# Hybrid attention and state-space block with product-key memory layer

A Trainium2 kernel in Tile, and a series of changes to it. Each change is traced through the code, then its result is given.

The kernel normalizes and projects 1024 tokens, runs attention and a chunked state-space scan, merges both, and then applies a memory layer selected by top-16 product keys. Many matmul operands are split into a rounded half and a remainder by `split` or `weights`, and `mm3` accumulates three products in PSUM on TensorE. In the memory layer the first 384 tokens gather their rows through the generator `fetched`, while the other 640 multiply a dense hidden layer by a gate table that is staged through `G_d`. Python emits both streams interleaved: `feed`, `follow`, `hide` and `tick` keep time estimates and step the generators. Tile orders the engines by the tiles they share, and each pool tag has a fixed number of slots.

## The inputs

The reference program's inputs, by name, type and shape:

~~~text
x: float32 [1, 1024, 1024]
c: float32 [1, 1024]
ada_w: float32 [1, 1024, 6144]
ada_b: float32 [1, 6144]
norm1_w: float32 [1, 1024]
w_in: float32 [1, 1024, 5408]
q_gain: float32 [1, 64]
k_gain: float32 [1, 64]
conv_w: float32 [1, 5, 1536]
conv_b: float32 [1, 1536]
dt_bias_f: float32 [1, 16]
dt_bias_b: float32 [1, 16]
a_log_f: float32 [1, 16]
a_log_b: float32 [1, 16]
d_skip: float32 [1, 16]
ssd_norm_w: float32 [1, 1024]
w_attn_up: float32 [1, 512, 1024]
w_ssd_up: float32 [1, 1024, 1024]
w_out: float32 [1, 1024, 1024]
norm2_w: float32 [1, 1024]
peer_w_query: float32 [1, 1024, 2048]
peer_keys1: float32 [1, 8, 128, 128]
peer_keys2: float32 [1, 8, 128, 128]
peer_u: float32 [1, 16384, 1024]
peer_v: float32 [1, 16384, 1024]
final_norm_w: float32 [1024]
~~~

## The kernel

This version passes the check below. Parts that the changes do not touch are left out, as marked.

~~~python
from collections import deque
from contextlib import ExitStack
import numpy as np
import concourse.bass as bass
import concourse.tile as tile
from concourse import mybir
from concourse._compat import with_exitstack
F32 = mybir.dt.float32
FR = mybir.dt.float32r
BF = mybir.dt.bfloat16
I32 = mybir.dt.int32
U32 = mybir.dt.uint32
AF = mybir.ActivationFunctionType
OP = mybir.AluOpType
AX = mybir.AxisListType
PSUM = bass.MemoryType.PSUM
D = 1024
S = 1024
TB = 384
NT = S // 128
NB = -(-TB // 128)
TA = S - TB
TQ = NB * 128
NJ = -(-TA // 512)
W2 = TA // NJ
CUTS = [(0, TQ)] + [(TQ + j * W2, W2) for j in range(NJ)]
EPS = 1e-6
NEG = -3.0e38
EG = 3
NPARK = 88
BSTEP = 3
FSTEP = 2
NROW = 9
VG = 4
ROUTE = 2.5
QUAD = 1.7
TOP = 1.8
QPOOL = 2
RSTEPS = 18
LEAD = 0.0
GTB = 1
PB = 7
NGA = 4
GB = 6
RDVE = 1
HOLD = 8
NAT = 8
DGET = 1.6
DLOAD = 1.6
WR = 3
NW = 1
KEEP = 4
SB = 3
NSTG = 2
WH = 2
WL = 2
VB = 3
M0 = 2
TBLK = max(w for w in range(4, 65, 4) if TA % w == 0)
C_ADAB, C_N1, C_N2, C_FN, C_SN, C_CW, C_CB, C_DS, C_QG, C_KG = 0, 48, 56, 64, 72, 80, 140, 152, 160, 161
N_COLS = 162
K_ID, K_SEL, K_ONE, K_FOLD, N_KA = 0, 128, 640, 768, 832
K_BSEL, K_QSEL, N_KN, K_HSEL, K_U, K_L, K_GT, K_LT, N_KB = 0, 32, 544, 544, 1568, 1696, 1824, 1952, 2080
K_IO, K_I50, N_KR = 0, 128, 178
PARKED = [c for c in range(128) if (c + 1) * NPARK // 128 > c * NPARK // 128]
PAIRS = [(a, b) for a in range(16) for b in range(16) if (a + 1) * (b + 1) <= 16]
LENS = [16 // (a + 1) for a in range(16)]
STARTS = [sum(LENS[:a]) for a in range(16)]
NCAND = len(PAIRS)
# ... lines 70 to 105 left out
def block(ctx, tc, A, out, dbg=None):
    nc = tc.nc
    dbg = dbg or {}
    V, ACT, PE, POOL = nc.vector, nc.scalar, nc.tensor, nc.gpsimd
    RSPLIT = [None, (V, POOL), (V, V)][RDVE]
    def dump(name, i, ap):
        if name in dbg:
            nc.sync.dma_start(dbg[name][i], ap)
    def pool(name, side="left", space=None):
        kw = {"space": space} if space is not None else {"side": side}
        return tc.alloc_tile_pool(name=name, bufs=1, reuse_waits="tile", **kw)
    dram = ctx.enter_context(tc.tile_pool(name="dram", bufs=1, space=bass.MemoryType.DRAM))
    const = ctx.enter_context(tc.tile_pool(name="const", bufs=1))
    ka = const.tile([128, N_KA], F32, name="ka")
    nc.sync.dma_start(ka, A["ka"])
    cols = const.tile([128, N_COLS], F32, name="cols")
    nc.sync.dma_start(cols, A["cols"])
    rows = const.tile([128, 64], F32, name="rows")
    nc.sync.dma_start(rows, A["rows"].to_broadcast([128, 64]))
    mod = const.tile([128, 48], F32, name="mod")
    A1 = const.tile([128, 8], F32, name="A1")
    A2 = const.tile([128, 8], F32, name="A2")
    ident = ka[:, K_ID:K_ID + 128]
    one = ka[:, K_ONE:K_ONE + 128]
    def scratch(shape, name):
        return dram.tile(shape, F32, name=name)
# ... lines 132 to 145 left out
    def f32(t):
        return t.bitcast(F32)
    def v2(ap):
        return ap.rearrange("p (s w) -> p s w", s=2)
    def split(src, hi, lo, eng=None):
        ACT.copy(hi, src)
        (eng or POOL).tensor_tensor(lo, src, f32(hi), op=OP.subtract)
    wp = pool("wp")
    def weights(src, kd, eng=None, late=None):
        hi = wp.tile([128, 8, 128], FR, name="wh", bufs=WH)
        lo = wp.tile([128, 8, 128], FR, name="wl", bufs=WL)
        for k in range(0, kd, 4):
            raw = wp.tile([128, 4, 128], F32, name="wr", bufs=WR)
            nc.sync.dma_start(raw, src[:, k:k + 4])
            if late is None:
                split(raw, hi[:, k:k + 4], lo[:, k:k + 4], eng and eng[k // 4])
                continue
            ACT.copy(hi[:, k:k + 4], raw)
            late.append(lambda k=k, raw=raw: ((eng and eng[k // 4]) or POOL).tensor_tensor(
                lo[:, k:k + 4], raw, f32(hi[:, k:k + 4]), op=OP.subtract))
        return hi, lo
    def mm3(o, w, x, first, last):
        (wh, wl), (xh, xl) = w, x
        PE.matmul(o, lhsT=wh, rhs=xh, start=first, stop=False)
        PE.matmul(o, lhsT=wh, rhs=xl, start=False, stop=False)
        PE.matmul(o, lhsT=wl, rhs=xh, start=False, stop=last)
    def sums(sq, acc, n, first, last, sel=None):
        q = n // 4
        for i in range(4):
            PE.matmul(acc[32 * i:32 * i + 32, :q], lhsT=one[:, 0:32] if sel is None else sel,
                      rhs=sq[:, i * q:(i + 1) * q], start=first, stop=last)
    def rstd(p, acc, n, scale, bufs=1):
        q = n // 4
        t, r, w = (p.tile([128, q], F32, name=f"rstd{i}_{q}", bufs=bufs) for i in range(3))
        V.tensor_scalar(t, acc[:, :q], scale, EPS, op0=OP.mult, op1=OP.add)
        ACT.activation(r, t, AF.Sqrt)
        V.reciprocal(r, r)
        for _ in range(2):
            V.tensor_tensor(w, r, r, op=OP.mult)
            V.scalar_tensor_tensor(w, w, -0.5, t, op0=OP.mult, op1=OP.mult)
            V.scalar_tensor_tensor(r, w, 1.5, r, op0=OP.add, op1=OP.mult)
        return r
    def rbcast(o, rs, n, sel=None):
        q = n // 4
        w = n if n <= 512 else n // 2
        for i in range(4):
            s, at = divmod(i * q, w)
            dst = o[:, s, at:at + q] if n > 512 else o[:, at:at + q]
            PE.matmul(dst, lhsT=(ka[:, K_SEL + 128 * i:K_SEL + 128 * (i + 1)] if sel is None else sel[:, 128 * i:128 * (i + 1)]),
                      rhs=rs, start=True, stop=True, skip_group_check=True)
        return o if n > 512 else o[:, :n]
    psA = pool("psA", space=PSUM)
    def P2():
        return psA.tile([128, 2, 512], F32, name="pa", bufs=3)
    def P1():
        return psA.tile([128, 512], F32, name="pb", bufs=2)
    hp = pool("hp", "right")
    hh = hp.tile([128, 8, S], FR, name="hh")
    hl = hp.tile([128, 8, S], FR, name="hl")
    p0 = pool("p0")
    def ada(i0, i1, new, cs):
        for i in range(i0, i1):
            at = new()
            nc.sync.dma_start(at, A["adaT"][i])
            V.scalar_tensor_tensor(at, at, 1.0, cs, op0=OP.mult, op1=OP.mult, accum_out=mod[:, i:i + 1])
        V.tensor_add(mod[:, i0:i1], mod[:, i0:i1], cols[:, C_ADAB + i0:C_ADAB + i1])
    def condition(cs):
        nc.sync.dma_start(cs, A["cv"].to_broadcast([128, D]))
        ACT.activation(cs, cs, AF.Silu)
        return cs
    def at_tile():
        return p0.tile([128, D], F32, name="at", bufs=NAT)
    done = manual("DVE", "Pool", "Activation")
    cs = condition(p0.tile([128, D], F32, name="cs"))
# ... lines 220 to 225 left out
    xt = p0.tile([128, 8, S], F32, name="xt")
    for m in range(8):
        nc.sync.dma_start(xt[:, m], A["xT"][:, m])
    FIRST = (4, 0, 1)
    acc = P1()
    for m in range(8):
        sq = p0.tile([128, S], F32, name="sq", bufs=2)
        ACT.activation(sq, xt[:, m], AF.Square)
        sums(sq, acc, S, m == 0, m == 7)
    raws = [p0.tile([128, 8, 128], F32, name="w3r", bufs=2) for _ in range(2)]
# ... lines 236 to 239 left out
    for raw in raws:
        W3.append([p0.tile([128, 8, 128], FR, name=n, bufs=2) for n in ("w3h", "w3l")])
        split(raw, *W3[-1])
    rb = p0.tile([128, S], F32, name="rb")
# ... lines 244 to 258 left out
    p0.release()
    def w_in(m, dest):
        wh, wl = weights(A["wi"][m], 8)
        for j in range(2):
            o = dest(j)
            for kd in range(8):
                js = slice(j * 512, (j + 1) * 512)
                mm3(o, (wh[:, kd], wl[:, kd]), (hh[:, kd, js], hl[:, kd, js]), kd == 0, kd == 7)
            yield j, o
    pq = pool("pq", "right")
    qs = [pq.tile([128, S], FR, name=f"qs{h}") for h in range(8)]
    kh = [pq.tile([128, S], FR, name=f"kh{h}") for h in range(2)]
    kl = [pq.tile([128, S], FR, name=f"kl{h}") for h in range(2)]
    vs = pq.tile([128, 8, 2, 2, 64], FR, name="vs")
    pr = pool("pr")
    kb = pr.tile([128, N_KN], F32, name="kb")
    nc.sync.dma_start(kb, A["kb"][:, :N_KN])
    cos = pr.tile([128, S], F32, name="cos")
    sin = pr.tile([128, S], F32, name="sin")
    nc.sync.dma_start(cos, A["rope"][0])
    nc.sync.dma_start(sin, A["rope"][1])
    def raw_tile(m):
        raw = pr.tile([128, S], F32, name="raw", bufs=5)
        o = P2()
        for j, oj in w_in(m, lambda j: o[:, j]):
            ACT.copy(raw[:, j * 512:(j + 1) * 512], oj)
        return raw
    def norms(m, raw):
        sq = pr.tile([128, S], F32, name="sq")
        ACT.activation(sq, raw, AF.Square)
        acc = P1()
        sums(sq, acc, S, True, True, kb[:, K_BSEL:K_BSEL + 32])
        return m, raw, rstd(pr, acc, S, 1.0 / 64, 3)
# ... lines 292 to 298 left out
    def heads(m, raw, r):
        rb = rbcast(P2(), r, S, kb[:, K_QSEL:K_QSEL + 512])
        g = cols[:, C_KG:C_KG + 1] if m == 4 else cols[:, C_QG:C_QG + 1]
        V.scalar_tensor_tensor(v2(raw), v2(raw), g, rb, op0=OP.mult, op1=OP.mult)
        sw = pr.tile([128, S], F32, name="sw")
        V.stream_shuffle(sw, raw, list(range(16, 32)) + list(range(16)))
        POOL.tensor_tensor(raw, raw, cos, op=OP.mult)
        V.tensor_tensor(sw, sw, sin, op=OP.mult)
        V.tensor_tensor(raw, raw, sw, op=OP.add)
        dump("qk", m, raw)
        a, b = raw[0:64], raw[64:128]
        if m < 4:
            e, f = qs[2 * m], qs[2 * m + 1]
            ACT.copy(e[0:64], a)
            V.tensor_tensor(e[64:128], a, f32(e)[0:64], op=OP.subtract)
            ACT.copy(f[64:128], b)
            V.tensor_tensor(f[0:64], b, f32(f)[64:128], op=OP.subtract)
        else:
            for g, src in ((0, a), (1, b)):
                own = f32(kh[g])[g * 64:g * 64 + 64]
                for s in range(2):
                    ACT.copy(kh[g][s * 64:s * 64 + 64], src)
                for s in range(2):
                    V.tensor_tensor(kl[g][s * 64:s * 64 + 64], src, own, op=OP.subtract)
    raws = []
    for m, o in zip(FIRST, O3):
        raw = pr.tile([128, S], F32, name="raw", bufs=5)
        ACT.copy(v2(raw), o)
        raws.append((m, raw))
    raws.append((2, raw_tile(2)))
    ready = [norms(*r) for r in raws[:3]]
    raws.append((3, raw_tile(3)))
    heads(*ready[0])
    heads(*ready[1])
    ready.append(norms(*raws[3]))
    last = raw_tile(5)
    heads(*ready[2])
# ... lines 336 to 344 left out
    dr = drp.tile([32, S], F32, name="dr")
    pc = pool("pc")
    half = pc.tile([128, 12], F32, name="half")
    V.tensor_scalar(half, cols[:, C_CB:C_CB + 12], 0.5, None, op0=OP.mult)
    def conv_tiles():
        for m in (8, 9, 10, 11, 12, 0, 1, 2, 3, 4, 5, 6, 7):
            if m == 12:
                for j, o in w_in(18, lambda j: psB.tile([128, 512], F32, name="w", bufs=1)):
# ... lines 353 to 355 left out
            pad = pc.tile([128, S + 4], F32, name="pad")
            POOL.memset(pad[:, 0:2], 0.0)
            POOL.memset(pad[:, S + 2:S + 4], 0.0)
            for j, o in w_in(6 + m, lambda j: psB.tile([128, 512], F32, name="w", bufs=1)):
                ACT.copy(pad[:, 2 + j * 512:2 + (j + 1) * 512], o)
            cv = pc.tile([128, S], F32, name="cv", bufs=2)
# ... lines 362 to 367 left out
            th = pc.tile([128, S], F32, name="th")
# ... lines 369 to 373 left out
    def probabilities(g, qb):
        for r in range(4):
            h = 4 * g + r
            o = psB.tile([128, 2, 512], F32, name="s", bufs=2)
# ... lines 378 to 381 left out
            st = pt.tile([128, 4], F32, name="st", bufs=6)
            V.tensor_reduce(st[:, 0:1], o, axis=AX.XY, op=OP.max)
            V.tensor_scalar(st[:, 1:2], st[:, 0:1], -0.125, None, op0=OP.mult)
            p = pt.tile([128, S], F32, name="p", bufs=PB)
# ... lines 386 to 389 left out
    def values(g, qb, P):
        oo = psB.tile([128, 512], F32, name="oo")
        def halves_of(sb):
            tp = psB.tile([128, 512], F32, name="tp", bufs=2)
            for r in range(4):
                PE.transpose(tp[:, r * 128:(r + 1) * 128], P[r][:, sb * 128:(sb + 1) * 128], ident)
            th = pt.tile([128, 512], FR, name="th", bufs=2)
            tl = pt.tile([128, 512], FR, name="tl", bufs=2)
# ... lines 398 to 406 left out
        low = pt.tile([64, 512], F32, name="low")
        ACT.copy(low, oo[64:128, :])
        at = pt.tile([128, 2, 128], F32, name="at")
        for s in range(2):
            V.tensor_tensor(at[s * 64:s * 64 + 64], oo.rearrange("p (m s q) -> p s m q", m=2, s=2)[0:64, s],
                            low.rearrange("p (m s q) -> p s m q", m=2, s=2)[:, s], op=OP.add)
        nc.sync.dma_start(att_d[:, 2 * g:2 * g + 2, qb * 128:(qb + 1) * 128], at)
    def gate_tiles():
        for m in range(24 - NGA, 24):
            t = pc.tile([128, S], F32, name="cv", bufs=2)
            for j, o in w_in(19 + m, lambda j: psB.tile([128, 512], F32, name="w", bufs=1)):
                ACT.copy(t[:, j * 512:(j + 1) * 512], o)
            nc.sync.dma_start(g_d[m - 8], t)
            yield
    def columns():
        yield from conv_tiles()
        yield from gate_tiles()
    conv = columns()
    vals = iter(())
    for g in range(2):
        for qb in range(8):
            P = []
# ... lines 429 to 446 left out
    def C2():
        return psC.tile([128, 2, 512], F32, name="pa", bufs=2)
    def C1():
        return psC.tile([128, 512], F32, name="pb", bufs=4 - NW)
    kbp = pool("kbp")
    kb = kbp.tile([128, N_KB], F32, name="kb")
# ... lines 453 to 455 left out
    mr = kbp.tile([128, 2, 128], FR, name="mr")
    dtp = pool("dtp")
    av = dtp.tile([128, 8, 32], F32, name="av")
    avh = dtp.tile([128, 8, 32], FR, name="avh")
    avl = dtp.tile([128, 8, 32], FR, name="avl")
    dt = dtp.tile([128, 8, 32], F32, name="dt")
    dd = dtp.tile([128, 8, 32], F32, name="dd")
    tot = dtp.tile([128, 8, 32], F32, name="tot")
    ysum = dtp.tile([128, S // 4], F32, name="ysum")
# ... lines 465 to 467 left out
    def W1():
        return spare[0]() if spare else psC.tile([128, 512], F32, name="w", bufs=NW)
    part1 = []
    def fill():
        for m in range(24 - NGA):
            for j, o in w_in(19 + m, lambda j: W1()):
                t = ss.tile([128, 512], F32, name="zg", bufs=2)
# ... lines 475 to 484 left out
        am = p.tile([128, 8, S], FR, name="am")
        la1.append(p)
        la1.append(part1)
        for m in range(4):
            for j in range(2):
                js = slice(j * 512, (j + 1) * 512)
                t = p.tile([128, 512], F32, name="gt", bufs=3)
                nc.sync.dma_start(t, att_d[:, m, js])
                split(t, am[:, m, js], am[:, 4 + m, js], V)
        for m in range(8):
            wh, wl = weights(A["wau"][m], 4)
            part1.append(p.tile([128, S], F32, name="mh", bufs=8))
            for j in range(2):
                js = slice(j * 512, (j + 1) * 512)
                gt = p.tile([128, 512], F32, name="gt", bufs=3)
# ... lines 500 to 513 left out
    def discretize():
# ... lines 515 to 518 left out
        w5 = wd.tile([128, 5, 8, 32], F32, name="w5")
# ... lines 520 to 534 left out
        ea = wd.tile([128, 32], F32, name="ea")
# ... lines 536 to 553 left out
    def tokens(c):
        cl = slice(c * 128, (c + 1) * 128)
        xc = ss.tile([128, 12, 128], F32, name="xc", bufs=2)
# ... lines 557 to 560 left out
        xk = ss.tile([128, D], F32, name="xk")
        ACT.copy(v2(xk), o)
        return xc, xk
    def states(c, d, xc, xk):
# ... lines 565 to 567 left out
        bk = ss.tile([128, 256], F32, name="bk")
        ACT.copy(bk, o[:, :256])
        xd = ss.tile([128, D], F32, name="xd")
# ... lines 571 to 576 left out
    def advance(src, o, c, d):
        dst = ss.tile([128, D], F32, name="St", bufs=2)
# ... lines 579 to 581 left out
        t = ss.tile([128, D], F32, name="adv")
# ... lines 583 to 586 left out
    def outputs(c, xc, xk, Sf):
        o = C1()
        for g in range(2):
            PE.matmul(o[:, g * 128:(g + 1) * 128], lhsT=xc[:, 8 + g], rhs=xc[:, 10 + g], start=True, stop=True,
                      skip_group_check=True)
        ov = o[:, :256].rearrange("p (g l) -> p g l", g=2)
        cb = ss.tile([128, 2, 2, 128], F32, name="cb")
        V.tensor_tensor(cb[:, 0], ov, mU.unsqueeze(1).to_broadcast([128, 2, 128]), op=OP.mult)
        V.tensor_tensor(cb[:, 1], ov, mL.unsqueeze(1).to_broadcast([128, 2, 128]), op=OP.mult)
        o = C1()
        for d, msk in ((0, mU), (1, mL)):
            PE.matmul(o[0:16, d * 128:(d + 1) * 128], lhsT=av[:, c, 16 * d:16 * d + 16], rhs=msk, start=True, stop=True,
                      skip_group_check=True)
        dec = ss.tile([16, 2, 128], F32, name="dec")
        ACT.activation(dec, o[0:16, :256].rearrange("p (d l) -> p d l", d=2), AF.Exp)
        Sb = None
        if c < 7:
            Sb = ss.tile([128, D], F32, name="Sb")
# ... lines 605 to 607 left out
        for g in range(2):
            R = []
            for d, msk in ((0, mU), (1, mL)):
                for nm, src in (("h", avh), ("l", avl)):
                    r = ss.tile([128, 8, 128], FR, name=f"r{d}{nm}")
# ... lines 613 to 617 left out
            for j in range(2):
                for i, (w, r) in enumerate(R):
                    PE.matmul(o[:, j], lhsT=w, rhs=r[:, 4 * j:4 * j + 4], start=(i == 0), stop=(i == 3))
            E = ss.tile([128, 8, 128], F32, name="E")
            ACT.activation(E.rearrange("p (s h) l -> p s (h l)", s=2), o, AF.Exp)
            M = ss.tile([128, 8, 128], F32, name="M", bufs=2)
            POOL.tensor_tensor(M, cb[:, 1, g:g + 1].to_broadcast([128, 8, 128]),
                               dt[:, c, 16 + 8 * g:24 + 8 * g].unsqueeze(2).to_broadcast([128, 8, 128]), op=OP.mult)
            for r in range(8):
                V.scalar_tensor_tensor(M[:, r], cb[:, 0, g], dt[:, c, 8 * g + r:8 * g + r + 1], M[:, r],
                                       op0=OP.mult, op1=OP.add)
            V.tensor_tensor(M, M, E, op=OP.mult)
            y = C1()
            for r in range(8):
                h = 8 * g + r
# ... lines 633 to 640 left out
            de = ss.tile([128, 2, 512], F32, name="de", bufs=2)
# ... lines 642 to 650 left out
            yt = ss.tile([128, 4, 128], F32, name="yt", bufs=2)
# ... lines 652 to 655 left out
            for j in range(4):
                m = 4 * g + j
                V.scalar_tensor_tensor(yt[:, j], xc[:, m], cols[:, C_DS + m:C_DS + m + 1], yt[:, j], op0=OP.mult, op1=OP.add)
            zt = ss.tile([128, 4, 128], F32, name="zt")
            nc.sync.dma_start(zt, z_d[:, 4 * g:4 * g + 4, cl_(c)])
# ... lines 661 to 663 left out
            if g == 0:
                oq = C1()
                qr = slice(32 * (c // 2), 32 * (c // 2) + 32)
            for j in range(4):
                PE.matmul(oq[qr, :128], lhsT=one[:, 0:32], rhs=zt[:, j], start=(g == 0 and j == 0),
                          stop=(g == 1 and j == 3))
            step(FSTEP)
        ACT.copy(ysum[qr, (c % 2) * 128:(c % 2) * 128 + 128], oq[qr, :128])
    def cl_(c):
        return slice(c * 128, (c + 1) * 128)
# ... lines 674 to 690 left out
    def P2():
        return psD.tile([128, 2, 512], F32, name="pa", bufs=2)
    def P1():
        return psD.tile([128, 512], F32, name="pb", bufs=4)
    def flat(ap):
        return ap.rearrange("p s w -> p (s w)")
# ... lines 697 to 706 left out
    bx = bp.tile([128, NB, 128], F32, name="bx")
    bidx = bp.tile([128, NB, 128], I32, name="bidx")
    bg = bp.tile([128, NB, 128], F32, name="bg")
# ... lines 710 to 713 left out
    def firsts(nm, dt):
        return [la.tile([128, TQ], dt, name="b" + nm, bufs=8) for _ in range(8)]
    def others(nm, dt):
        return [hx.tile([128, TA], dt, name="a" + nm, bufs=8) for _ in range(8)]
    def halves(nm, dt):
        return list(zip(firsts(nm, dt), others(nm, dt)))
    def part(x, m, t0, n):
        return x[m][0][:, t0:t0 + n] if t0 + n <= TQ else x[m][1][:, t0 - TB:t0 - TB + n]
    def long(name, bufs=2):
        return (lt if name == "t" else lg).tile([128, S], F32, name=name, bufs=bufs)
    def spread(t, hi, lo, m):
        for t0, n in ((0, TQ), (TQ, S - TQ)):
            split(t[:, t0:t0 + n], part(hi, m, t0, n), part(lo, m, t0, n), None if t0 else V)
    def product(w, xh, xl, consume):
        wh, wl = w
        for t0, n in CUTS:
            o = P1()[:, :n]
            for kd in range(8):
                mm3(o, (wh[:, kd], wl[:, kd]), (part(xh, kd, t0, n), part(xl, kd, t0, n)), kd == 0, kd == 7)
            consume(t0, n, o)
# ... lines 734 to 738 left out
    for m in range(8):
        t = long("t")
        for t0, n in ((0, TQ), (TQ, S - TQ)):
            V.scalar_tensor_tensor(t[:, t0:t0 + n], part(yy, m, t0, n), cols[:, C_SN + m:C_SN + m + 1], rb[:, t0:t0 + n],
                                   op0=OP.mult, op1=OP.mult)
        spread(t, yh, yl, m)
        dump("ssd", m, t)
    for _ in filler:
        pass
    ada(16, 48, lambda: long("sq"), condition(long("t")))
    V.scalar_tensor_tensor(A2, mod[:, 32:40], 1.0, cols[:, C_N2:C_N2 + 8], op0=OP.add, op1=OP.mult)
    dump("mod", slice(None), mod)
    def side(k):
        return lg.tile([128, (TQ, TA)[k]], F32, name=f"gt{k}", bufs=2)
    ml = la1.tile([128, 8, S], FR, name="am")
    mh = []
    for m in range(8):
# ... lines 756 to 759 left out
        mh.append(la1.tile([128, S], FR, name="mh", bufs=8))
        def gate(t0, n, o):
            c0 = TQ if t0 else 0
            gt = gts[t0 > 0]
            c = slice(c0, c0 + gt.shape[-1])
            V.tensor_tensor(gt[:, t0 - c0:t0 - c0 + n], o, gt[:, t0 - c0:t0 - c0 + n], op=OP.mult)
            if t0 + n == c.stop:
                V.tensor_tensor(gt, gt, part1[m][:, c], op=OP.add)
                split(gt, mh[m][:, c], ml[:, m, c])
                dump("merged", (m, slice(None), c), gt)
        product(weights(A["wsu"][m], 8), yh, yl, gate)
    x1 = halves("h", F32)
    squares = {}
    def total(lo, acc):
        if lo in squares:
            m, sq = squares.pop(lo)
            sums(sq, acc, sq.shape[-1], m == 0, m == 7)
    def mixed_out(cuts, acc):
        lo, hi = cuts[0][0], sum(cuts[-1])
        W, O = {}, {}
        def begin(m):
            W[m] = weights(A["wo"][m], 8)
            O[m] = [P1()[:, :n] for _, n in cuts]
# ... lines 783 to 807 left out
    def normed(cuts, acc):
# ... lines 809 to 816 left out
        for m in range(8):
# ... lines 818 to 823 left out
            if lo == 0:
# ... lines 825 to 827 left out
                hc = lg.tile([128, NB, 128], F32, name="hc", bufs=2)
# ... lines 829 to 847 left out
    kr = rt.tile([128, N_KR], F32, name="kr")
# ... lines 849 to 855 left out
    best = [bw.tile([128, 4, 2, 8, 16], F32, name="best", bufs=2) for _ in range(2)]
    where = [bw.tile([128, 4, 2, 8, 16], U32, name="where", bufs=2) for _ in range(2)]
    sp = pool("sp", "right")
    keys = sp.tile([128, 16, 128], F32, name="keys")
    nc.sync.dma_start(keys, A["keys"])
    def query(w, q, cuts):
        wh, wl = w
        for t0, n in cuts:
            o = P1()[:, :n]
            for kd in range(8):
                mm3(o, (wh[:, kd], wl[:, kd]), (part(xh, kd, t0, n), part(xl, kd, t0, n)), kd == 0, kd == 7)
            ACT.copy(q[:, t0:t0 + n], o)
            yield n * 24 * 4.2e-4
    def score(m, q, blks):
        n = len(blks)
        s = sp.tile([128, n, 128], F32, name="s", bufs=SB)
        for i0 in range(0, n, 4):
            o = P1().rearrange("p (b k) -> p b k", b=4)
            some = blks[i0:i0 + 4]
            for i, b in enumerate(some):
                PE.matmul(o[:, i], lhsT=q[:, b * 128:(b + 1) * 128], rhs=keys[:, m], start=True, stop=True, skip_group_check=True)
            ACT.copy(s[:, i0:i0 + len(some)], o[:, :len(some)])
        return s
    def top(m, s, b):
        h, x = divmod(m, 2)
        t = sp.tile([128, 128], F32, name="st", bufs=2)
        v, w = best[b // 4][:, b % 4, x, h], where[b // 4][:, b % 4, x, h]
        V.max(v[:, 0:8], s)
        V.match_replace(t, v[:, 0:8], s, NEG)
        V.max(v[:, 8:16], t)
        V.max_index(w[:, 0:8], v[:, 0:8], s)
        V.max_index(w[:, 8:16], v[:, 8:16], t)
    def new_q():
        return sp.tile([128, S], F32, name="q", bufs=2)
# ... lines 890 to 902 left out
    io = psE.tile([128, 512], F32, name="io")
    ACT.copy(io[:, :N_KR], kr)
    iota, i50 = io[:, K_IO:K_IO + 128], io[:, K_I50:K_I50 + NCAND]
    banks = [0, 0]
    def P1():
        banks[0] += banks[1]
        return psE.tile([128, 512], F32, name="io" if banks[0] % 4 == 3 else "pb", bufs=1 if banks[0] % 4 == 3 else 3)
    def wide():
        return psE.tile([128, 2, 512], F32, name="gx")
    routed = {}
    ready = []
    def route(blk):
        def T(shape, name, dt=F32, bufs=1):
            return rd.tile(shape, dt, name=name, bufs=bufs)
# ... lines 917 to 954 left out
        def picked(h):
            V.tensor_reduce(ex[:, h], oh.pop(h), axis=AX.X, op=OP.add)
# ... lines 957 to 993 left out
    def across(ef):
        o = P1()
        for i in range(3):
            PE.transpose(o[:, i * 128:(i + 1) * 128], ef[:, i], ident)
        ig = ip.tile([128, 3, 128], F32, name="rig", bufs=NT - TB // 128)
        ACT.copy(ig.rearrange("p a b -> p (a b)"), o[:, :384])
        return ig
    def final(p, src, t0, n, x1):
# ... lines 1002 to 1011 left out
        for m in range(0, 8, 2):
            some = []
            for _ in range(2):
                some.append(p.tile([128, n], F32, name="fsq", bufs=2))
# ... lines 1016 to 1028 left out
    def fetched():
        zb = [rt.tile([128, 4, 160], F32, name=f"zb{i}") for i in range(2)]
# ... lines 1031 to 1033 left out
        def rows(tab, idx):
            r = rt.tile([128, D], F32, name="br", bufs=NROW)
            POOL.indirect_dma_start(out=r, out_offset=None, in_=A[tab],
                                    in_offset=bass.IndirectOffsetOnAxis(ap=idx, axis=0))
            return r
        def drain(keep):
            while sum(n for n, _ in ahead) > keep:
                yield from ahead.pop(0)[1]()
        for b in range(NB):
            assert b in ready
            a = rt.tile([128, 128], F32, name="ba", bufs=2)
            ixt = rt.tile([128, 128], I32, name="ixt", bufs=2)
            aT = rt.tile([128, 128], F32, name="aT")
            yield from drain(NROW - 1)
            st = rt.tile([128, D], F32, name="br", bufs=NROW)
            nc.sync.dma_start(st, h2t_d[b])
            hrow = []
            def begin(st=st, hrow=hrow):
                hrow.append(wide())
                ACT.copy(hrow[0], v2(st))
                return
                yield
            def dot(s, r, a=a, hrow=hrow):
                V.scalar_tensor_tensor(v2(r), v2(r), 1.0, hrow[0], op0=OP.mult, op1=OP.mult, accum_out=a[:, s:s + 1])
                return
                yield
            def flipped(b=b, ixt=ixt):
                o = P1()
                PE.transpose(o[:, :128], bx[:, b], ident)
                V.tensor_copy(ixt, o[:, :128])
            def weights_of(b=b, a=a, aT=aT):
# ... lines 1065 to 1069 left out
                yield "w"
                o = P1()
                PE.transpose(o[:, :128], a, ident)
                ACT.copy(aT, o[:, :128])
            ahead.append((1, begin))
            for s in range(128):
                yield from drain(NROW - 1)
                r = rows("u", bidx[:, b, s:s + 1])
                ahead.append((1, lambda s=s, r=r, dot=dot: dot(s, r)))
                if s == 96:
                    flipped()
                yield "u"
            ahead.append((0, weights_of))
            acc = []
            def add(i, R, aT=aT, acc=acc):
                if not acc:
                    acc.append(wide())
                z = zb[i // VG % 2]
                if i % VG == 0:
                    ACT.copy(z[:, :, 31:31 + 32 * VG:32], aT.rearrange("p (g i) -> p g i", g=4)[:, :, i:i + VG])
                at = 31 + 32 * (i % VG) - i
                for h in range(2):
                    for g in range(4):
                        PE.matmul(acc[0][32 * g:32 * g + 32, h], lhsT=z[:, g, at:at + 32], rhs=R[g][:, h * 512:(h + 1) * 512],
                                  start=(i == 0), stop=(i == 31))
                return
                yield
            def finish(b=b, acc=acc):
                s = rt.tile([128, D], F32, name="bacc")
# ... lines 1099 to 1105 left out
                x1 = rt.tile([128, 8, 128], F32, name="bacc")
                yield from final(rt, o, b * 128, 128, x1)
            for i in range(32):
                R = []
                for g in range(4):
                    yield from drain(NROW - 1 - g)
                    R.append(rows("v", ixt[:, 32 * g + i:32 * g + i + 1]))
                    yield "v"
                ahead.append((4, lambda i=i, R=R, add=add: add(i, R)))
            ahead.append((0, finish))
        yield from drain(0)
        while ahead:
            yield from ahead.pop(0)[1]()
    fetch = fetched()
    credit = 0.0
    gone = 0
    def step_fetch():
        nonlocal gone
        gone += 1
        return next(fetch, None)
    def pump(k):
        nonlocal credit
        credit += k
        while credit >= 1:
            credit -= 1
            step_fetch()
# ... lines 1132 to 1140 left out
    late = []
    def lows():
        while late:
            late.pop(0)()
    def load():
        lows()
        src = next(sources, None)
        if src is not None:
            loaded.append(weights(src, 8, halves_by, late))
    load()
    load()
    lows()
    def hidden_parts(c):
        uh, ul = loaded.popleft()
        a = dn.tile([128, TA], F32, name="a", bufs=2)
        done = 0
        for j in range(NJ):
            o = psE.tile([128, 512], F32, name="hb", bufs=2)[:, :W2]
            js = slice(j * W2, (j + 1) * W2)
            for kd in range(8):
                mm3(o, (uh[:, kd], ul[:, kd]), (h2h[kd][:, js], h2l[kd][:, js]), kd == 0, kd == 7)
                done += 1
                if done == 4 * NJ:
                    lows()
                if done % (2 * NJ) == 0 and done < 8 * NJ:
                    yield None
            ACT.activation(a[:, js], o, AF.Gelu_apprx_tanh)
        load()
        yield a
    def parking():
        for i, c in enumerate(PARKED):
            for a in hidden_parts(c):
                if a is not None:
                    nc.sync.dma_start(a_d[i], a)
                yield
    park = parking()
    def quad(ig, t):
        x = gp.tile([128, 2, 4, 128], F32, name="quad", bufs=GB)
        V.tensor_tensor(x, iota.unsqueeze(1).unsqueeze(1).to_broadcast([128, 2, 4, 128]),
                        ig[:, 0:2, t:t + 4].unsqueeze(3).to_broadcast([128, 2, 4, 128]), op=OP.is_equal)
        return x
    def weighted(x, ig, t):
        if t // 4 % 4 < QPOOL:
            POOL.tensor_tensor(x[:, 1], x[:, 1], ig[:, 2, t:t + 4].unsqueeze(2).to_broadcast([128, 4, 128]), op=OP.mult)
        else:
            for j in range(4):
                ACT.activation(x[:, 1, j], x[:, 1, j], AF.Identity, scale=ig[:, 2, t + j:t + j + 1])
# ... lines 1188 to 1199 left out
    def feed():
        nonlocal at_pe, at_dve, at_dma
        if not early:
            at_dma = max(at_pe, at_dve)
        while at_dma < max(at_pe, at_dve):
            kind = step_fetch()
            if kind is None:
                at_dma = 1e9
                break
            if kind == "w":
                break
            at_dma += DGET
            if kind == "u":
                at_dve += 1.25
            else:
                at_pe += 0.46
    def run(job, us):
        nonlocal at_dve
        next(job, None)
        at_dve += us
        feed()
    def parked_part():
        nonlocal parks, at_pe, at_dma
        parks += 1
        at_pe += part_us
        at_dma += park_dma
        next(park, None)
    def hide(us, lead=0.0):
        nonlocal at_pe
        at_pe += us
        while at_pe < at_dve + lead and parks < 4 * NPARK - HOLD:
            parked_part()
        feed()
# ... lines 1233 to 1242 left out
    def follow(us):
        nonlocal at_pe
        at_pe += us
        feed()
        while at_dve < at_pe:
            if tops:
                top(*tops.popleft())
                run(iter(()), TOP)
            if at_dve < at_pe:
                if next(rout, 0) == 0:
                    run(iter(()), at_pe - at_dve)
                else:
                    run(iter(()), ROUTE)
    q0 = None
    for m in range(17):
        if m < 16:
            q = new_q()
            for us in query(loaded.popleft(), q, CUTS[1:]):
                follow(us)
                lows()
            load()
            at_dma += DLOAD
        if q0 is not None:
            while len(tops) > (SB - 1) * len(rest):
                top(*tops.popleft())
                run(iter(()), TOP)
            s = score(m - 1, q0, rest)
            follow(0.22 * len(rest))
            tops.extend((m - 1, s[:, i], b) for i, b in enumerate(rest))
        q0 = q
        if m < 16:
# ... lines 1274 to 1276 left out
    while tops:
        top(*tops.popleft())
        run(iter(()), TOP)
        hide(0.0)
    for _ in rout:
        run(iter(()), ROUTE)
        hide(0.0)
    sp.release()
    b0 = TB // 128
    crossed = {}
    halves_by = RSPLIT
    for blk in rest:
        steps = 0
        for _ in route(blk):
            run(iter(()), ROUTE)
            hide(0.0, LEAD)
            steps += 1
            if steps == 5 and blk > b0:
                crossed[blk - 1] = across(routed.pop(blk - 1))
    halves_by = None
    hide(0.0, 4 * part_us)
    for blk in sorted(routed):
        crossed[blk] = across(routed.pop(blk))
    rd.release()
    bw.release()
    gp = pool("gp", "right")
    stg = None
    def placed():
        nonlocal stg
        t, x = made.pop(0)
        if t % TBLK == 0:
            stg = [gp.tile([128, 128 // NSTG, TBLK], F32, name="stg", bufs=NSTG + 1) for _ in range(NSTG)]
        place(stg, t % TBLK // 4, x)
        if (t + 4) % TBLK == 0:
            w = 128 // NSTG
            for u in range(NSTG):
                nc.sync.dma_start(G_d[:, t // TBLK, w * u:w * u + w], stg[u])
    made = []
    compared = []
    for t in range(TB, S, 4):
        blk = t // 128
        made.append((t - TB, quad(crossed[blk], t % 128)))
        if compared:
            weighted(*compared.pop())
        compared.append((made[-1][1], crossed[blk], t % 128))
        run(iter(()), QUAD)
        at_dma += 0.8
        if len(made) == GB:
            placed()
            hide(0.9)
        else:
            hide(0.0)
    weighted(*compared.pop())
    while made:
        placed()
        hide(0.9)
    done()
    banks[1] = 1
    gp.release()
    ip.release()
    d2 = pool("d2")
    acc = d2.tile([128, 8, TA], F32, name="acc")
    groups = [range(i, min(i + EG, 128)) for i in range(0, 128, EG)]
    MIX = 3 * EG * TA * 4.5e-4
# ... lines 1341 to 1343 left out
    W = {}
    def turns(grp):
        full = [k for k in range(len(grp)) if grp[k] not in PARKED]
        return full[:1] + [k for k in range(len(grp)) if grp[k] in PARKED] + full[1:]
    jobs = []
    def tick(us, dma=0.0):
        nonlocal at_pe, at_dma
        if jobs:
            jobs.pop(0)()
        at_pe += us
        at_dma += dma
        feed()
    def hidden(c):
        for a in hidden_parts(c):
            tick(part_us, DLOAD / 4)
        return a
    def parked(c):
        a = dn.tile([128, TA], F32, name="a", bufs=2)
        nc.sync.dma_start(a, a_d[PARKED.index(c)])
        return a
    def weigh(c, a, gt):
        av_ = a.rearrange("p (b t) -> p b t", t=TBLK)
        V.tensor_tensor(av_, av_, gt, op=OP.mult)
        wh = d2.tile([128, TA], FR, name="Wh", bufs=EG + 1)
        wl = d2.tile([128, TA], FR, name="Wl", bufs=EG + 1)
        ACT.copy(wh, a)
        if jobs:
            jobs.pop(0)()
        V.tensor_tensor(wl, a, f32(wh), op=OP.subtract)
        W[c] = (wh, wl)
    T = {}
    def vtab(c, u):
        raw = d2.tile([128, 4, 128], F32, name="vr", bufs=VB)
        nc.sync.dma_start(raw, A["v"][128 * c:128 * (c + 1), 512 * u:512 * u + 512].rearrange("p (a b) -> p a b", a=4))
        hi = d2.tile([128, 4, 128], FR, name=f"vh{u}", bufs=EG)
        lo = d2.tile([128, 4, 128], FR, name=f"vl{u}", bufs=EG)
        split(raw, hi, lo, V)
        T[c, u] = (hi, lo)
        nonlocal at_dma
        at_dma += DLOAD / 2
    def mixed(grp, halves=(range(NJ),), during={}, after=None):
        seq = [grp[i] for i in turns(grp)]
        for hv, m in [(hv, m) for hv in halves for m in range(8)]:
            for j in hv:
                js = slice(j * W2, (j + 1) * W2)
                o = P1()[:, :W2]
                for n, c in enumerate(seq):
                    wh, wl = W[c]
                    vh, vl = T[c, m // 4]
                    mm3(o, (vh[:, m % 4], vl[:, m % 4]), (wh[:, js], wl[:, js]), n == 0, n == len(grp) - 1)
                if after is not None:
                    after(m, j, js, o)
                elif grp is groups[0]:
                    ACT.copy(acc[:, m, js], o)
                else:
                    V.tensor_tensor(acc[:, m, js], acc[:, m, js], o, op=OP.add)
            if m in during:
                during[m]()
            tick(MIX)
    done = manual("DVE", "Pool")
    def places(grp):
        gt = d2.tile([128, TA // TBLK, EG, TBLK], F32, name="gt", bufs=GTB)
        nc.sync.dma_start(gt[:, :, :len(grp)], G_d[:, :, grp[0]:grp[-1] + 1])
        return gt
    gt = places(groups[0])
    parks = 4 * NPARK - parks
    at_dma += load_dma * EG
    for i, _ in enumerate(park):
        tick(part_us, park_dma)
        if parks - 1 - i in groups[0]:
            vtab(parks - 1 - i, 0)
    for gi, grp in enumerate(groups):
        if gi:
            gt = places(grp)
            at_dma += load_dma * (len(grp) + sum(c in PARKED for c in grp))
        todo = turns(grp)
        c0 = grp[todo[0]]
        a0 = parked(c0) if c0 in PARKED else hidden(c0)
        def w0():
            weigh(c0, a0, gt[:, :, todo[0]])
        if gi == 0:
            w0()
            jobs.extend(lambda c=c: vtab(c, 1) for c in grp)
        else:
            def first(grp=grp):
                jobs.append(lambda: vtab(grp[0], 0))
                w0()
            during = {M0: first}
            for k, c in enumerate(grp[1:]):
                during[5 + k] = lambda c=c: vtab(c, 0)
            mixed(groups[gi - 1], during=during)
            jobs.extend(lambda c=c: vtab(c, 1) for c in grp)
        for k in todo[1:]:
            c = grp[k]
            if c in PARKED:
                weigh(c, parked(c), gt[:, :, k])
                feed()
            else:
                weigh(c, hidden(c), gt[:, :, k])
    while jobs:
        tick(0)
    pump(10 ** 4)
    done()
    for m in range(8):
        x1 = rt.tile([128, TA], F32, name="br", bufs=NROW)
        nc.sync.dma_start(x1, x1_d[:, m, TB:])
        V.scalar_tensor_tensor(acc[:, m], acc[:, m], mod[:, 40 + m:41 + m], x1, op0=OP.mult, op1=OP.add)
    total = [psE.tile([128, 512], F32, name="hb", bufs=2) for _ in range(2)]
    def last(m, j, js, o):
        x = acc[:, m, js]
        V.scalar_tensor_tensor(x, o, mod[:, 40 + m:41 + m], x, op0=OP.mult, op1=OP.add)
        sq = rt.tile([128, W2], F32, name="br", bufs=NROW)
        ACT.activation(sq, x, AF.Square)
        sums(sq, total[j], W2, m == 0, m == 7)
        if m == 7:
            rb = rbcast(P1(), rstd(rt, total[j], W2, 1.0 / D), W2)
            for k in range(8):
                x = acc[:, k, js]
                V.scalar_tensor_tensor(x, x, cols[:, C_FN + k:C_FN + k + 1], rb, op0=OP.mult, op1=OP.mult)
                if k % 2:
                    nc.sync.dma_start(out[:, k - 1:k + 1, TB + j * W2:TB + (j + 1) * W2], acc[:, k - 1:k + 1, js])
# ... lines 1465 to 1473 left out
_INS = ["xT", "cv", "adaT", "wi", "wau", "wsu", "wo", "wq", "keys", "u", "uT", "v", "cols", "rows", "ka", "kb", "kr", "rope"]
def lay_out(x, c, ada_w, ada_b, norm1_w, w_in, q_gain, k_gain, conv_w, conv_b, dt_bias_f, dt_bias_b, a_log_f, a_log_b,
# ... lines 1476 to 1480 left out
    def col(a):
        return a.reshape(-1, 128).T
# ... lines 1483 to 1485 left out
    cols = np.concatenate([
        col(ada_b[0]), col(norm1_w[0]), col(norm2_w[0]), col(final_norm_w), col(ssd_norm_w[0]),
        conv_w[0].T.reshape(12, 128, 5).transpose(1, 0, 2).reshape(128, 60), col(conv_b[0]),
        col(np.repeat(d_skip[0], 64)), col(np.tile(q_gain[0], 2)), col(np.tile(k_gain[0], 2))], axis=1)
# ... lines 1490 to 1498 left out
_SHAPES = {"wi": (43, 128, 8, 128), "wsu": (8, 128, 8, 128), "wo": (8, 128, 8, 128), "wq": (16, 128, 8, 128)}
def build(nc, arrays, out, dbg=None):
    A = {}
    for n in _INS:
        a = arrays[n]
        A[n] = nc.dram_tensor(n, a.shape, mybir.dt.from_np(a.dtype), kind="ExternalInput").ap()
    with tile.TileContext(nc) as tc:
        block(tc, A, out, dbg)
def prepare(inputs):
    arr = lay_out(**{n: np.asarray(a) for n, a in inputs.items()})
    return {n: np.ascontiguousarray(a.reshape(_SHAPES.get(n, a.shape))) for n, a in arr.items()}
def kernel(**inputs):
# ... lines 1511 to 1514 left out
    out = nc.dram_tensor("out", (128, 8, S), F32, kind="ExternalOutput").ap()
# ... lines 1516 to 1520 left out
~~~

## The check

Each version is built for the chip and then run in the instruction-level simulator with its race detector on. The run must end, and the outputs must be finite and agree with the reference within bounds. A version can fail by a data race (a PSUM bank conflict among them), a semaphore race, a deadlock, NaN or inf, wrong values, a read of memory that it has not written, or a refusal by the build. The simulator fills memory that was never written with NaN and refuses most reads of bytes that still belong to an earlier tile. Tile gives a tile its slot at its first write; tiles of one tag take their slots in the order in which the code first writes them, while other ready work may be reordered; a deadlock over slots is found when the kernel is built.

## Change 1, to the kernel above

~~~diff
--- before.py
+++ after.py
@@ -1206,8 +1206,6 @@
             if kind is None:
                 at_dma = 1e9
                 break
-            if kind == "w":
-                break
             at_dma += DGET
             if kind == "u":
                 at_dve += 1.25
@@ -1247,7 +1245,7 @@
         while at_dve < at_pe:
             if tops:
                 top(*tops.popleft())
-                run(iter(()), TOP)
+                run(iter(()), 1.4)
             if at_dve < at_pe:
                 if next(rout, 0) == 0:
                     run(iter(()), at_pe - at_dve)
@@ -1259,7 +1257,6 @@
             q = new_q()
             for us in query(loaded.popleft(), q, CUTS[1:]):
                 follow(us)
-                lows()
             load()
             at_dma += DLOAD
         if q0 is not None:
~~~

The change lets `feed()` run past a `"w"` step, lowers the time estimate for `top` in `follow`, and drops the `lows()` call inside the query loop. Two things are to be checked: whether every `wl` half is written by a deferred `lows()` before `query` reads it, and whether the fetch work emitted past `"w"` finds its `psE` and `br` slots without a circular wait.

`load()` calls `lows()` before it appends a new entry, so only the newest entry can still have its subtractions in `late`. The opening `load()`, `load()`, `lows()` completes two entries. Each consumer pops the older entry and ends with `load()`, whose `lows()` completes the entry popped next. `query` yields only after eight `mm3` calls have read every `wl[:, kd]`, so the dropped call never served the query's own `wl`. The two `wr` tiles in `late` are freed before two more load, within `WR = 3`.

The break at `"w"` left `at_dma` unchanged, so the next `feed()` resumed the same generator; its internal order stays, and 1.4 only moves `at_dve`. `flipped` and `weights_of` copy their `P1()` tile out in the step that takes it. `query` and `mixed` copy theirs out before reaching `feed()`, and `hidden_parts` holds `hb`, another tag. In `ahead`, `weights_of` and every `add` stand behind the last dot, so `acc` takes `gx` after `hrow`. `drain(NROW - 1 - g)` leaves at most 8 - g rows queued, `R` holds g, and the new row is at most the ninth of nine.

Verdict: it passes the check.

Result: the version passed the check.

## Change 2, to the kernel above

~~~diff
--- before.py
+++ after.py
@@ -1108,8 +1108,8 @@
             for i in range(32):
                 R = []
                 for g in range(4):
-                    yield from drain(NROW - 1 - g)
                     R.append(rows("v", ixt[:, 32 * g + i:32 * g + i + 1]))
+                    yield from drain(NROW - 2 - g)
                     yield "v"
                 ahead.append((4, lambda i=i, R=R, add=add: add(i, R)))
             ahead.append((0, finish))
@@ -1152,19 +1152,18 @@
     lows()
     def hidden_parts(c):
         uh, ul = loaded.popleft()
+        o = [P1()[:, :W2] for _ in range(NJ)]
+        for kd in range(8):
+            for j in range(NJ):
+                js = slice(j * W2, (j + 1) * W2)
+                mm3(o[j], (uh[:, kd], ul[:, kd]), (h2h[kd][:, js], h2l[kd][:, js]), kd == 0, kd == 7)
+            if kd == 3:
+                lows()
+            if kd % 2 and kd < 7:
+                yield None
         a = dn.tile([128, TA], F32, name="a", bufs=2)
-        done = 0
         for j in range(NJ):
-            o = psE.tile([128, 512], F32, name="hb", bufs=2)[:, :W2]
-            js = slice(j * W2, (j + 1) * W2)
-            for kd in range(8):
-                mm3(o, (uh[:, kd], ul[:, kd]), (h2h[kd][:, js], h2l[kd][:, js]), kd == 0, kd == 7)
-                done += 1
-                if done == 4 * NJ:
-                    lows()
-                if done % (2 * NJ) == 0 and done < 8 * NJ:
-                    yield None
-            ACT.activation(a[:, js], o, AF.Gelu_apprx_tanh)
+            ACT.activation(a[:, j * W2:(j + 1) * W2], o[j], AF.Gelu_apprx_tanh)
         load()
         yield a
     def parking():
~~~

The change issues each `"v"` gather before its `drain`, and makes `hidden_parts` accumulate `NJ` column parts together in `P1()` tiles instead of `hb` tiles. Two things are to be checked: whether each `br` slot that a `rows("v", ...)` write waits for can be released, including just after the `"u"` loop, and whether `P1()` tiles held across yields leave slots for its other callers.

In the `"u"` loop `drain(NROW - 1)` precedes each gather and the append follows it, so the loop ends with nine dots queued, s = 119 to 127, on all nine `br` slots. The first `rows("v", ...)` asks for a tenth tile. `drain(7)` follows without a yield and emits dots 119 and 120 on VectorE. They need their rows and `hrow[0]`, all from earlier code, and nothing from the waiting gather, so dot 119 frees its slot. From then on in the block's `"v"` loop at most 7 - g rows are queued and `R` holds g + 1: at most eight, which makes every later gather of that loop at most the ninth.

`pb` has three slots of one bank each, so the two interleaved groups start in separate banks. The pair holds two slots across yields. `query`, `score`, `across`, `place`, `flipped` and `weights_of` each copy one tile out before taking another, so one slot serves them, and `mixed` runs while no pair is open. With `banks[1] = 1`, a fetch tile whose tag is taken waits for the pair's Gelu. The pair's remaining matmuls read `uh`, `ul`, `h2h` and `h2l`, all written beforehand, and as ready work they may be ordered ahead of that tile's transpose, so the pair never waits for it.

Verdict: it passes the check.

Result: the version passed the check.

## Change 3, to the kernel above

~~~diff
--- before.py
+++ after.py
@@ -40,7 +40,8 @@
 LEAD = 0.0
 GTB = 1
 PB = 7
-NGA = 4
+NGA = 6
+NGQ = 2
 GB = 6
 RDVE = 1
 HOLD = 8
@@ -329,6 +330,12 @@
     ready = [norms(*r) for r in raws[:3]]
     raws.append((3, raw_tile(3)))
     heads(*ready[0])
+    for m in range(24 - NGQ, 24):
+        t = pr.tile([128, S], F32, name="sq")
+        o = P2()
+        for j, oj in w_in(19 + m, lambda j: o[:, j]):
+            ACT.copy(t[:, j * 512:(j + 1) * 512], oj)
+        nc.sync.dma_start(g_d[m - 8], t)
     heads(*ready[1])
     ready.append(norms(*raws[3]))
     last = raw_tile(5)
@@ -412,7 +419,7 @@
                             low.rearrange("p (m s q) -> p s m q", m=2, s=2)[:, s], op=OP.add)
         nc.sync.dma_start(att_d[:, 2 * g:2 * g + 2, qb * 128:(qb + 1) * 128], at)
     def gate_tiles():
-        for m in range(24 - NGA, 24):
+        for m in range(24 - NGA, 24 - NGQ):
             t = pc.tile([128, S], F32, name="cv", bufs=2)
             for j, o in w_in(19 + m, lambda j: psB.tile([128, 512], F32, name="w", bufs=1)):
                 ACT.copy(t[:, j * 512:(j + 1) * 512], o)
@@ -590,9 +597,11 @@
             PE.matmul(o[:, g * 128:(g + 1) * 128], lhsT=xc[:, 8 + g], rhs=xc[:, 10 + g], start=True, stop=True,
                       skip_group_check=True)
         ov = o[:, :256].rearrange("p (g l) -> p g l", g=2)
-        cb = ss.tile([128, 2, 2, 128], F32, name="cb")
-        V.tensor_tensor(cb[:, 0], ov, mU.unsqueeze(1).to_broadcast([128, 2, 128]), op=OP.mult)
-        V.tensor_tensor(cb[:, 1], ov, mL.unsqueeze(1).to_broadcast([128, 2, 128]), op=OP.mult)
+        oq = C1()
+        cu = oq[:, 256:512].rearrange("p (g l) -> p g l", g=2)
+        cb = ss.tile([128, 2, 128], F32, name="cb")
+        V.tensor_tensor(cb, ov, mL.unsqueeze(1).to_broadcast([128, 2, 128]), op=OP.mult)
+        V.tensor_tensor(cu, ov, mU.unsqueeze(1).to_broadcast([128, 2, 128]), op=OP.mult)
         o = C1()
         for d, msk in ((0, mU), (1, mL)):
             PE.matmul(o[0:16, d * 128:(d + 1) * 128], lhsT=av[:, c, 16 * d:16 * d + 16], rhs=msk, start=True, stop=True,
@@ -621,10 +630,10 @@
             E = ss.tile([128, 8, 128], F32, name="E")
             ACT.activation(E.rearrange("p (s h) l -> p s (h l)", s=2), o, AF.Exp)
             M = ss.tile([128, 8, 128], F32, name="M", bufs=2)
-            POOL.tensor_tensor(M, cb[:, 1, g:g + 1].to_broadcast([128, 8, 128]),
+            POOL.tensor_tensor(M, cb[:, g:g + 1].to_broadcast([128, 8, 128]),
                                dt[:, c, 16 + 8 * g:24 + 8 * g].unsqueeze(2).to_broadcast([128, 8, 128]), op=OP.mult)
             for r in range(8):
-                V.scalar_tensor_tensor(M[:, r], cb[:, 0, g], dt[:, c, 8 * g + r:8 * g + r + 1], M[:, r],
+                V.scalar_tensor_tensor(M[:, r], cu[:, g], dt[:, c, 8 * g + r:8 * g + r + 1], M[:, r],
                                        op0=OP.mult, op1=OP.add)
             V.tensor_tensor(M, M, E, op=OP.mult)
             y = C1()
@@ -662,7 +671,6 @@
             nc.sync.dma_start(y_d[:, 4 * g:4 * g + 4, cl_(c)], yt)
             ACT.activation(zt, yt, AF.Square)
             if g == 0:
-                oq = C1()
                 qr = slice(32 * (c // 2), 32 * (c // 2) + 32)
             for j in range(4):
                 PE.matmul(oq[qr, :128], lhsT=one[:, 0:32], rhs=zt[:, j], start=(g == 0 and j == 0),
@@ -745,9 +753,7 @@
         dump("ssd", m, t)
     for _ in filler:
         pass
-    ada(16, 48, lambda: long("sq"), condition(long("t")))
-    V.scalar_tensor_tensor(A2, mod[:, 32:40], 1.0, cols[:, C_N2:C_N2 + 8], op0=OP.add, op1=OP.mult)
-    dump("mod", slice(None), mod)
+    cs = condition(long("t"))
     def side(k):
         return lg.tile([128, (TQ, TA)[k]], F32, name=f"gt{k}", bufs=2)
     ml = la1.tile([128, 8, S], FR, name="am")
@@ -768,6 +774,9 @@
                 split(gt, mh[m][:, c], ml[:, m, c])
                 dump("merged", (m, slice(None), c), gt)
         product(weights(A["wsu"][m], 8), yh, yl, gate)
+        ada(16 + 4 * m, 20 + 4 * m, lambda: long("sq"), cs)
+    V.scalar_tensor_tensor(A2, mod[:, 32:40], 1.0, cols[:, C_N2:C_N2 + 8], op0=OP.add, op1=OP.mult)
+    dump("mod", slice(None), mod)
     x1 = halves("h", F32)
     squares = {}
     def total(lo, acc):
~~~

The change moves two gate tiles into the projection phase, puts `cu` into the PSUM tile `oq`, which is now taken earlier, and spreads `ada` over the merge loop. Two things are to be checked: whether `cu` keeps its values through the matmuls that start in the `oq` bank, and whether `C1()` has slots for every tile needed while `oq` is held through `outputs`.

`oq` is one 2 KiB bank of 512 columns; `cu` occupies 256 to 511 and VectorE writes it before the loop over `g`. The only matmuls into `oq` write `oq[qr, :128]`, columns 0 to 127 of one 32-partition quadrant. Their start at `g == 0`, `j == 0` clears written-bits over the bank and that quadrant but leaves the data, by the Trainium skill's PSUM page. VectorE reads do not consult those bits, so `cu[:, 1]` is intact at `g == 1`. `M` lies in SBUF, so each instruction has one PSUM input, and GpSimd reads only the SBUF tiles `cb` and `dt`.

`C1()` has `4 - NW` = 3 slots. The first `o` and `oq` take two; the write of `cu` is the last reader of that `o`. The second `o` is freed by the `dec` activation, and `y` again makes two. The kernel above already holds `oq` through the whole `g == 1` pass, so those same lines fit beside it at `g == 0`. `ACT.copy(ysum[...])` frees `oq`.

Elsewhere, gates 0–17, 18–21 and 22–23 are each produced once, and `ada` fills 16 to 47 before `A2` reads 32 to 39.

Verdict: it passes the check.

Result: the version passed the check.
